# A change to a kernel

A Trainium2 kernel in raw Bass. Each change is traced through the code before it is run; then its result is given, and at the end why.

## The inputs

From the reference program:

~~~python
D_MODEL = 1024
BATCH = 1
SEQ = 256
DEPTH = 2
HEAD_DIM = 64
A_HEADS = 8
A_KV_HEADS = 2
B_GROUPS = ((128, 1), (512, 4), (2048, 16))
B_HEADS_PER_GROUP = 4
B_HEADS = len(B_GROUPS) * B_HEADS_PER_GROUP
GRID_W = 64
ROPE_THETA = 10000.0
Q_BLOCK = 128
N_EXPERTS = 16
N_GROUPS = 4
EXPERTS_PER_GROUP = N_EXPERTS // N_GROUPS
TOP_K = 2
D_EXPERT = 256
LN_EPS = 1e-5
RMS_EPS = 1e-6
DN_ALPHA = (2.0 * DEPTH) ** 0.25
DN_BETA = (8.0 * DEPTH) ** -0.25
A_Q = A_HEADS * HEAD_DIM
A_KV = A_KV_HEADS * HEAD_DIM
B_W = B_HEADS * HEAD_DIM
B_OUT = B_HEADS_PER_GROUP * HEAD_DIM
N_IN = A_Q + 2 * A_KV + 3 * B_W + 2 * D_MODEL
IN_SPLITS = (A_Q, A_Q + A_KV, A_Q + 2 * A_KV, A_Q + 2 * A_KV + B_W,
             A_Q + 2 * A_KV + 2 * B_W, A_Q + 2 * A_KV + 3 * B_W)
CHUNK = 64
N_A_LAYERS = max(1, DEPTH // 2)
N_B_LAYERS = DEPTH - N_A_LAYERS
GLA_HEADS = 4
GLA_DK = D_MODEL // 2 // GLA_HEADS
GLA_DV = D_MODEL // GLA_HEADS
GLA_GATE_RANK = 16
GLA_GATE_TAU = 16.0
DIFF_HEADS = 8
def setup_inputs(seed=0):
    out = dict(first_inputs(seed))
    for name, value in second_inputs(seed + 1).items():
        if name != "x":
            out[name + "_2"] = value
    return out
def setup_inputs(seed=0):
    import zlib
    import numpy as np
    out = dict(_drawn_inputs(seed))
    spreads = {}
    factors = {'b_ada': 3.032,
     'q_norm_g': 8.0,
     'k_norm_g': 8.0,
     'a_b_gate_2': 4.058,
     'a_g_norm_2': 7.878,
     'b_lam_k1_2': 2.88,
     'b_lam_q2_2': 64.0,
     'b_lam_k2_2': 200.0,
     'b_g_sub_2': 22.014,
     'moe_b_group_2': 7.162,
     'moe_b_router_2': 8.0}
    for name, (base, spread) in spreads.items():
        noise = np.random.default_rng([zlib.crc32(name.encode()), seed]).standard_normal(out[name].shape)
        drawn = base * np.exp(spread * noise) if base else spread * noise
        out[name] = jnp.asarray(drawn.astype(out[name].dtype))
    for name, factor in factors.items():
        out[name] = (out[name] * factor).astype(out[name].dtype)
    return out
~~~

## The kernel

This version passes the check below. Parts that the changes do not touch are left out, as marked.

~~~python
import math
from contextlib import ExitStack
import numpy as np
import concourse.bass as bass
from concourse import mybir
F32 = mybir.dt.float32
F32R = mybir.dt.float32r
I32 = mybir.dt.int32
ALU = mybir.AluOpType
ACT = mybir.ActivationFunctionType
AX = mybir.AxisListType.X
P = 128
T = 256
TT = T // P
D = 1024
KD = D // P
DEPTH = 2
# ... lines 18 to 28 left out
DDV = 128
BUCKETS, MAX_DIST = 32, 128
ALPHA = (2.0 * DEPTH) ** 0.25
# ... lines 32 to 37 left out
W = 512
SLOT = 4096
RING = 3
ADA_SLOTS = 6 * D // W
IN_SLOTS = 6
GATE_SLOTS = 4
CAP = P // 2
# ... lines 45 to 48 left out
ADA_IN_MIXER = [[(0, n) for n in range(4, 10)] + [(1, n) for n in range(4)] + [(0, 10), (0, 11)],
                [(1, n) for n in range(4, ADA_SLOTS)]]
ADA_BEHIND_IN = [[0, 1, 1, 2, 2, 3, 4], [0, 1, 2, 3, 4]]
ADA_SUMMED_AFTER_IN = [[1, 2, 2, 3, 3, 4, 5], [1, 2, 3, 4, 5]]
ADA_AROUND_ROPE = [((1, 2), (3, 4), (5, 6)), ((1, 2), (3,), (4,))]
ATTENTION_SLOTS = [
    (("ada", 0), ("gate", 0), ("ada", 1), ("gate", 1), ("ada", 2), ("gate", 2), ("ada", 3), ("gate", 3), ("ada", 4)),
    (("ada", 0), ("gate", 0), ("ada", 1), ("gate", 1), ("ada", 2), ("gate", 2), ("gate", 3))]
# ... lines 57 to 62 stand in the diff
    [("ada_first", len(ADA_FIRST))]
    + [(f"{w}{l}", n) for l in range(DEPTH) for w, n in
     (("in", IN_SLOTS + len(ADA_BEHIND_IN[l])), *((f"{what}{i}_", 1) for what, i in ATTENTION_SLOTS[l]),
      ("pa", 1), ("pb", 1), ("out", 2), ("moe", MOE_SLOTS_1))]
    + [("gla_in", 6), ("gla_out", 2), ("moe2", MOE_SLOTS_2), ("v", 1), ("kvq", 1), ("kvq_rest", 3), ("v_rest", 1), ("diff_out", 2), ("moe3", MOE_SLOTS_2)]
):
    SLOTS[_name] = N_SLOTS
    N_SLOTS += _n
CONST = {}
N_CONST = 0
for _name, _n in (("ident", P), ("eps_ln", 1), ("eps_rms", 1), ("one", 1), ("cos", TT * 32), ("sin", TT * 32),
                  ("later", P), ("before", P), ("place", CAP), ("in_chunk", 2), ("visible", 3 * P),
                  ("behind", 16), ("fold", 32), ("bucket", W), ("dist0", TT * T), ("dist1", T), ("dist2", T),
                  ("spare", W)):
    CONST[_name] = (N_CONST, _n)
    N_CONST += _n
VECS = {}
N_VECS = 0
for _name, _n in (("qn0", HD), ("qn1", HD), ("kn0", HD), ("kn1", HD), ("router_bias", NE),
                  ("lq1", HD), ("lk1", HD), ("lq2", HD), ("lk2", HD), ("b_group0", 4),
                  ("b_router0", NE), ("b_group1", 4), ("b_router1", NE)):
    VECS[_name] = (N_VECS, _n)
    N_VECS += _n
N_EARLY_VECS = VECS["b_group0"][0]
COLS = {}
N_COLS = 0
for _name, _n in (("c", KD), ("router", KD * 32), *((f"mix{l}", 2 * KD) for l in range(DEPTH)),
                  *((f"b_ada{l}", 6 * KD) for l in range(DEPTH)), ("route0", KD * 32), ("route1", KD * 32), ("lr", KD * LR), ("g_sub", 1), ("g_norm", KD),
                  *((f"norm{i}", 2 * KD) for i in range(4))):
    COLS[_name] = (N_COLS, _n)
    N_COLS += _n
N_EARLY_COLS = COLS["route0"][0]
ROWS = {}
N_ROWS = 0
for _name, _n in (("ada0", W), ("ada1", W), ("gate2", W), ("b_gate", W), ("rel", DH)):
    ROWS[_name] = (N_ROWS, _n)
    N_ROWS += _n
def in_slot(l, b):
    return SLOTS[f"in{l}"] + b + sum(x < b for x in ADA_BEHIND_IN[l])
def ada_slot(l, i):
    b = ADA_BEHIND_IN[l][i]
    return in_slot(l, b) + 1 + i - ADA_BEHIND_IN[l].index(b)
def ada_index(l, i):
    return len(ADA_BEHIND_IN[l]) + i
def ada_before(l):
    return len(ADA_FIRST) + sum(len(ADA_IN_MIXER[i]) for i in range(l))
# ... lines 109 to 116 left out
    def made(self, sem):
        self.own[sem.name] = self.own.get(sem.name, 0) + 1
        return self.own[sem.name]
# ... lines 120 to 137 left out
def ring_order():
    banks, rounds, last = [], [], [-RING + b for b in range(RING)] + [None] * len(OPEN)
    for s in range(N_SLOTS):
        for b, spans in OPEN.items():
            inside = any(first <= s < end for first, end in spans)
            if inside and last[b] is None:
                last[b] = -N_SLOTS
            elif not inside:
                last[b] = None
        b = min((b for b in range(BANKS) if last[b] is not None), key=lambda i: last[i])
# ... lines 148 to 160 left out
def build(nc, x, consts, vecs, cols, rows, ln_vecs, stream, rel_rows, out):
    with ExitStack() as ctx:
        def sb(name, n, parts=P):
            return ctx.enter_context(nc.sbuf_tensor(name, [parts, n], F32))
        def sb_twin(name, n, parts=P):
            at = -(-nc.sbuf_base // 32) * 32
            return sb(name, n, parts), nc.alloc_sbuf_tensor_at(f"{name}_r", [parts, n], F32R, offset=at)
        def sem(name):
            return ctx.enter_context(nc.semaphore(name))
# ... lines 170 to 185 stand in the diff
        route = sb("route", 24 * TT * NE)
        comb_slot = sb("comb_slot", PAIRS)
        overflow = ctx.enter_context(nc.sbuf_tensor("overflow", [P, 1], I32))
        neg_max, exp_sum = sb("neg_max", 8), sb("exp_sum", 8)
        lam = sb("lam", 8)
        route_w = sb("route_w", KD * 32)
        row_sums = sb("row_sums", 8 * 32)
        token = sb("token", 8)
        scrap = sb("scrap", DEPTH * ADA_SLOTS + 2)
        warm = sb("warm", 24)
        area, area_r = sb_twin("area", 18432)
        ring.extend(area[:, 18432 - (i + 1) * SLOT:18432 - i * SLOT] for i in range(2))
        ring.append(cst[:, CONST["bucket"][0]:CONST["bucket"][0] + SLOT])
        ring.append(area[:, 1792:1792 + SLOT])
        ring.append(early[:, :])
# ... lines 201 to 204 left out
        def const(name):
            o, n = CONST[name]
            return cst[:, o:o + n]
        def vector_(name):
            o, n = VECS[name]
            return vec_early[:, o:o + n] if o < N_EARLY_VECS else vec[:, o - N_EARLY_VECS:o - N_EARLY_VECS + n]
        def col_at(o, n):
            return col_early[:, o:o + n] if o < N_EARLY_COLS else col[:, o - N_EARLY_COLS:o - N_EARLY_COLS + n]
# ... lines 213 to 251 left out
        Y_HI, Y_LO = (area_r[:, 7680 + D * i:7680 + D * (i + 1)].rearrange("p (a n) -> p a n", a=2) for i in range(2))
        PARTS = area[:, 9728:9728 + T]
        COMB = cut(2048, NE, T)
        ALL_GATE, ALL_UP = (mt_sb[:, D * i:D * (i + 1)].rearrange("p (k n) -> p k n", k=KD) for i in range(2))
        ALL_DOWN, ALL_SILU, ALL_ACT = xn_sb[:, 0:1024], xn_sb[:, 1024:1280], xn_sb[:, 1280:1536]
        GK, GV, GR = cut(0, TT, W), cut(1024, TT, D), cut(3072, TT, D)
# ... lines 258 to 263 left out
        QT2, KT2, V2 = cut(0, 2 * 4, T), cut(2048, 2 * 4, T), cut(4096, TT, D)
# ... lines 265 to 273 left out
        work = [ctx.enter_context(nc.psum_tensor(f"work{i}", [P, W], F32)) for i in range(4)]
        acc = [ctx.enter_context(nc.psum_tensor(f"acc{i}", [P, W], F32)) for i in range(4)]
# ... lines 276 to 282 left out
        first_loaded, inputs_loaded, tables_loaded, consts_set = (
            sem(n) for n in ("first_loaded", "inputs_loaded", "tables_loaded", "consts_set"))
        act_chain, dve_chain, pool_chain = sem("act_chain"), sem("dve_chain"), sem("pool_chain")
        ln_loaded, ln_used, rows_loaded = sem("ln_loaded"), sem("ln_used"), sem("rows_loaded")
        ada_ready, ada_used, silu_spread = (sem(n) for n in ("ada_ready", "ada_used", "silu_spread"))
# ... lines 288 to 327 left out
        block = ctx.enter_context(nc.Block())
# ... lines 329 to 333 left out
        def _(sp):
            sp.dma_start(col_early, cols[:, 0:N_EARLY_COLS]).then_inc(first_loaded, 16)
            sp.dma_start(cst[:, 0:N_EARLY], consts[:, 0:N_EARLY]).then_inc(first_loaded, 16)
            sp.dma_start(col[:, :], cols[:, N_EARLY_COLS:N_COLS]).then_inc(first_loaded, 16)
# ... lines 338 to 341 left out
            for s in range(RING, N_SLOTS):
# ... lines 343 to 345 left out
                elif first_of_span(s) and b == RING + 4:
                    sp.wait_ge(k_decayed, 1)
                elif first_of_span(s):
                    sp.wait_ge(acc_filled, 4 * (2 * sum(s >= SLOTS[name] for name in MOE_NAMES) - 1))
                if nth_round(s) > 1:
                    sp.wait_ge(slot_used[b], nth_round(s) - 1)
                sp.dma_start(ring[b][:, :], stream[s, :, :]).then_inc(slot_loaded[b], 16)
            for t in range(TT):
                sp.wait_ge(out_ready, t + 1)
                sp.dma_start(out[t * P:(t + 1) * P, :], X[:, t, :]).then_inc(out_stored, 16)
            sp.wait_ge(out_stored, 16 * TT)
        @block.gpsimd
        def _(pool):
            pool.memset(ones[:, :], 1.0).then_inc(consts_set, 1)
            pool.memset(silu_wide[:, :], 0.0).then_inc(consts_set, 1)
            def load_ln(n):
                if n:
                    pool.wait_ge(ln_used, n)
                pool.dma_start(LNV, bass.AP(ln_vecs.tensor, n * 2 * D, [[0, P], [D, 2], [1, D]]))\
# ... lines 365 to 370 stand in the diff
                .then_inc(tables_loaded, 16)
            pool.dma_start(cst[:, N_EARLY:CONST["spare"][0]], consts[:, N_EARLY:CONST["spare"][0]]).then_inc(tables_loaded, 16)
            load_ln(0)
            n_chain, n_done = [0], [0]
            def ada(l, i):
                s = SLOTS[f"ada{i}_{l}"]
                n = ada_before(l) + ada_index(l, i)
                pool.wait_ge(slot_loaded[RING_BANK[s]], 16 * nth_round(s))
                a = ada_acc[:, (n % 2) * W:(n % 2 + 1) * W]
                w = slot(s)[:, :]
                by_k = w.rearrange("p (k n) -> p k n", k=KD)
                pool.tensor_tensor(by_k, by_k, silu_c[:, :, None].to_broadcast([P, KD, W]), ALU.mult).then_inc(pool_chain, 1)
                for half in (SLOT // 2, SLOT // 4):
                    pool.wait_ge(pool_chain, n_chain[0] + 1)
                    n_chain[0] += 1
                    pool.tensor_tensor(w[:, 0:half], w[:, 0:half], w[:, half:2 * half], ALU.add).then_inc(pool_chain, 1)
                n_chain[0] += 1
                pool.wait_ge(pool_chain, n_chain[0])
                pool.wait_ge(ada_used, n - 1)
                pool.tensor_tensor(a, w[:, 0:W], w[:, W:2 * W], ALU.add).then_inc(ada_by_pool, 1)
                n_done[0] += 1
                pool.wait_ge(ada_by_pool, n_done[0])
                pool.memset(scrap[:, n:n + 1], 0.0).then_inc(slot_used[RING_BANK[s]], 1)
            def low_part(number):
                pool.wait_ge(x_hi_ready, TT * number + 1)
                pool.tensor_tensor(X_LO[:, 0, :], XN[:, 0, :], X_HI[:, 0, :], ALU.subtract).then_inc(x_lo_ready, 1)
            pool.wait_ge(act_chain, 1)
            for l in range(DEPTH):
                for i in range(ADA_BY_DVE[l], len(ADA_IN_MIXER[l]) - len(ADA_BEHIND_IN[l])):
                    ada(l, i)
# ... lines 401 to 420 left out
        def _(pe):
# ... lines 422 to 425 left out
            pe.wait_ge(consts_set, 2)
# ... lines 427 to 430 left out
            def natural(dst, src, w, c0, n, t, last=None, ks=range(KD)):
# ... lines 432 to 435 left out
                if last is not None:
                    ins.then_inc(last, 1)
            def natural_by_parity(dst, w, c0, n, r, last=None):
# ... lines 439 to 441 left out
                if last is not None:
                    ins.then_inc(last, 1)
            def flipped(dst, src, w, c0, last=None, ks=KD, k0=0, n=P):
# ... lines 445 to 447 left out
                if last is not None:
# ... lines 449 to 488 left out
            def release(s):
                if J.j >= 4:
                    pe.wait_ge(bank_drained[(J.j) % 4], nth(J.j - 4))
                pe.matmul(work[J.j % 4][0:1, 0:1], ones[:, 0:1], ones[:, 0:1], start=True, stop=True)\
                    .then_inc(slot_used[RING_BANK[s]], 1)
            def project_out(name, src, ready, sum_rows=False):
                for t in range(TT):
                    for n in range(2):
# ... lines 497 to 503 left out
                        else:
                            natural(acc[2 * n + t][:, :], src, w, 0, W, t, acc_filled)
                            if sum_rows and n == 0:
                                j, bank, filled = begin()
                                pe.wait_ge(rows_split, C.seen(rows_split))
                                pe.matmul(bank[:, 0:4 * 32], ones[:, :], PB[0][:, 1024:1152], start=True, stop=True).then_inc(filled, 1)
# ... lines 510 to 522 left out
            def route_logits(n, ready, between=None):
# ... lines 524 to 528 left out
                if between is not None:
# ... lines 530 to 533 left out
            def moe(number, fc):
# ... lines 535 to 543 left out
                pe.matmul(bank[:, NE:2 * NE], ones[:, :], chosen[:, 0, :], start=False, stop=True)
                pe.matmul(bank[:, 2 * NE:3 * NE], ones[:, :], chosen[:, 0, :], start=True, stop=False)
                pe.matmul(bank[:, 2 * NE:3 * NE], ones[:, :], chosen[:, 1, :], start=False, stop=True).then_inc(counted, 1)
                if number < DEPTH:
                    pe.wait_ge(late_drained, len(ADA_LATE) * (number + 1))
                def gather(double, kk, bank):
                    pe.wait_ge(sel_ready, 4 * number + double + 1)
                    for k in range(2):
                        c = (2 * kk + k) * P
                        for n, (x_part, t) in enumerate((x_part, t) for x_part in (X_HI, X_LO) for t in range(TT)):
# ... lines 554 to 563 left out
                def up(p):
# ... lines 565 to 572 left out
                    for q in range(fc):
# ... lines 574 to 580 left out
                        for kk in range(ks):
# ... lines 582 to 586 left out
                            for half in range(2 * fc * P // W):
                                for e in range(2):
                                    at = (p % 2 * 2 + e) * CAP
                                    ins = pe.matmul(banks[half][e * CAP:(e + 1) * CAP, :], tokens[:, k, at:at + CAP],
                                                    w[:, kk, e, half * W:(half + 1) * W], start=k == 0, stop=k == KD - 1)
                        ins.then_inc(slot_used[RING_BANK[s]], 1)
                def spread_places(b):
                    for i in range(2):
                        for t in range(TT):
                            at = (2 * b + i) * 2 * CAP
                            ins = pe.transpose(work[3][:, i * T + t * P:i * T + (t + 1) * P],
                                               SEL_F[:, t, at:at + 2 * CAP], ident)
# ... lines 599 to 610 left out
                def scatter(p, ns=range(2)):
                    for n in ns:
                        pe.wait_ge(y_lo_ready, 2 * (before_pairs + p) + n + 1)
                        for t in range(TT):
                            for part in (Y_HI, Y_LO):
                                ins = pe.matmul(acc[2 * n + t][:, :], BACK[:, p, t * P:(t + 1) * P], part[:, n, :],
                                                start=p == 0 and part is Y_HI, stop=p == PAIRS - 1 and part is Y_LO)
# ... lines 618 to 648 left out
                def all_tokens():
# ... lines 650 to 671 left out
                    with pe.Fori(0, PAIRS * steps) as i:
                        pe.wait_ge(rest["loaded"], i * (16 * (2 * fc + 1)) + 16 * (2 * fc + 1))
                        for half, w in enumerate((ALL_GATE, ALL_UP)):
# ... lines 675 to 724 left out
                    ins = pe.matmul(bank[g:g + 32, :], silu_wide[:, 32 * k:32 * (k + 1)], w[:, k, :],
                                    start=k < 4, stop=k >= 4)
                ins.then_inc(filled, 1)
                return i
            ada_done = [0]
            def ada_sums(l, n, bank, filled):
# ... lines 731 to 737 stand in the diff
                    for c in range(4):
                        ins = pe.matmul(bank[:, c:c + 1], a[:, c * P:(c + 1) * P], ones[:, 0:1], start=True, stop=True)
                ins.then_inc(filled, 1)
            def ada_finish(l, n, parts):
                pe.wait_ge(fill_drained[parts % 3], parts // 3 + 1)
                i, bank, filled = fill()
                ada_sums(l, n, bank, filled)
            def ada_late(l):
                for i, n in enumerate(ADA_LATE):
                    pe.wait_ge(ada_by_pool, C.seen(ada_by_pool))
                    ada_sums(l, n, LATE_BANKS[i], late_filled)
            def ada_after_in(l, b):
                for (layer, n), at in zip(ADA_IN_MIXER[l], ADA_SUMMED_AFTER_IN[l]):
                    if at != b:
                        continue
                    pe.wait_ge(ada_ready, C.seen(ada_ready))
                    j, bank, filled = begin()
                    ada_sums(layer, n, bank, filled)
            pe.wait_ge(rows_split, C.seen(rows_split))
            pe.matmul(work[0][:, 0:4 * 32], ones[:, :], area[:, 512:640], start=True, stop=True).then_inc(rows_ready, 1)
# ... lines 758 to 771 left out
            for l in range(DEPTH):
# ... lines 773 to 776 left out
                for b in range(IN_SLOTS):
# ... lines 778 to 789 left out
                    elif b == 0:
                        for t in range(TT):
                            one_natural(s, 0, W, t, last_use=t == 1)
                    elif b == 5:
# ... lines 794 to 797 left out
                    elif l and b == 1:
                        two_flipped(s, T, last_use=True)
                    elif b in (1, 4):
# ... lines 801 to 806 left out
                            else:
                                natural_by_parity(bank[:, t * T:(t + 1) * T], w, T, T, t, filled if t else None)
                        if b == 1:
                            two_flipped(s, T, last_use=True)
                        else:
                            release(s)
                    else:
# ... lines 814 to 820 stand in the diff
                    w = weights(s)
                    j, bank, filled = fill()
                    flipped(bank[:, 0:T], HT, w, i % 2 * T)
                    flipped(bank[:, T:2 * T], HT, w, i % 2 * T + P, filled)
                def ada_end(step):
                    if step < ADA_AT_STEP[l]:
                        done = ada_ready if step < ADA_BY_DVE[l] else ada_by_pool
                        pe.wait_ge(done, C.seen(done))
                        i, bank, filled = fill()
                        ada_sums(*ADA_IN_MIXER[l][ada_index(l, step)], bank, filled)
# ... lines 831 to 849 left out
                def values(v, p, first, last, diagonal=False):
                    bank = acc[3]
                    for kt in range(TT):
                        at, n = (kt * P, P) if diagonal else (0, T)
                        for e in range(2):
                            pe.matmul(bank[HD * e:HD * (e + 1), at:at + n], v[e][:, kt, :], p[e][:, kt, :],
                                      start=first and kt == 0, stop=False)
                        for e in range(2):
                            ins = pe.matmul(bank[HD * e:HD * (e + 1), T + at:T + at + n], ones[:, 0:HD], p[e][:, kt, :],
# ... lines 859 to 950 left out
                wb = slot(sbb)[:, 0:2 * D].rearrange("p (k n) -> p k n", k=2)
# ... lines 952 to 969 left out
            pe.matmul(bank[0:DH, :], rows_("rel", BUCKETS), cst[0:BUCKETS, CONST["bucket"][0]:CONST["bucket"][0] + W],
# ... lines 971 to 982 left out
            for t in range(TT):
                j, bank, filled = begin()
                pe.matmul(bank[:, :], LRT[:, t * P:(t + 1) * P], rows_("gate2", LR), start=True, stop=False)
                pe.matmul(bank[:, :], ones[0:1, :], rows_("b_gate", 1), start=False, stop=True).then_inc(filled, 1)
# ... lines 987 to 1104 left out
            def values_diff(p):
                j, bank, filled = begin()
                for e in range(2):
                    h = 2 * p + e
                    for qt in range(TT):
                        for kt in range(qt + 1):
                            o, at = (e * TT + qt) * DDV, (kt + qt) * P
# ... lines 1112 to 1205 left out
        def _(act):
# ... lines 1207 to 1211 left out
            act.wait_ge(consts_set, 2)
# ... lines 1213 to 1227 left out
            def table_for(func):
                at = warms[0]
# ... lines 1230 to 1288 left out
            def moe(number, fc, func, scale, shift):
# ... lines 1290 to 1321 left out
                def all_tokens():
# ... lines 1323 to 1333 left out
                    with act.Fori(0, PAIRS) as i:
                        for step in range(steps):
# ... lines 1336 to 1344 left out
                            act.dma_start(ALL_DOWN, w[:, o:o + D]).then_inc(rest["loaded"], 16)
# ... lines 1346 to 1366 left out
            def ada_out(l, n, bank, drained, count):
                part, half = n // 2, n % 2
                if part % 3 == 2:
                    act.activation(GAIN[:, part // 3, half * W:half * W + T], bank[:, 0:T], ACT.Copy).then_inc(ada_used, 1)
# ... lines 1371 to 1376 left out
                for c in range(4):
                    ins = act.activation(mod_col[:, o + c:o + c + 1], bank[:, c:c + 1], ACT.Identity,
                                         bias=col_at(b + 4 * n + c, 1))
                    if c == 0:
                        ins.then_inc(ada_used, 1)
# ... lines 1382 to 1386 left out
            def ada_after_in(l, b):
                for (layer, n), at in zip(ADA_IN_MIXER[l], ADA_SUMMED_AFTER_IN[l]):
# ... lines 1389 to 1392 left out
                    ada_out(layer, n, work[j % 4], bank_drained[j % 4], nth(j))
# ... lines 1394 to 1547 left out
            def take_o(t):
                act.wait_ge(o_ready, t + 1)
                act.activation(XN[:, t, 0:W], acc[2][:, :], ACT.Copy)
                act.activation(XN[:, t, W:D], acc[3][:, :], ACT.Copy).then_inc(o_taken, 1)
# ... lines 1552 to 1642 left out
        def _(dve):
# ... lines 1644 to 1647 left out
            dve.wait_ge(consts_set, 2)
# ... lines 1649 to 1668 left out
            def normalised(t):
                for n in range(2):
                    part = slice(n * W, (n + 1) * W)
                    dve.tensor_scalar(XN[:, t, part], X[:, t, part], mean_var[:, 2 * t:2 * t + 1], rstd[:, t:t + 1],
                                      ALU.subtract, ALU.mult).then_inc(xn_ready, 1)
                    C.made(xn_ready)
                dve.wait_ge(xn_ready, C.own[xn_ready.name])
            def full_norm(t):
                dve.scalar_tensor_tensor(XN[:, t, :], X[:, t, :], mean_var[:, 2 * t:2 * t + 1], LNV[:, 0, :],
                                         ALU.subtract, ALU.mult).then_inc(dve_chain, 1)
                dve.wait_ge(dve_chain, C.made(dve_chain))
                take_root(t)
                done = ln_used if t else dve_chain
                dve.scalar_tensor_tensor(X[:, t, :], XN[:, t, :], rstd[:, t:t + 1], LNV[:, 1, :],
                                         ALU.mult, ALU.add).then_inc(done, 1)
                dve.wait_ge(done, C.made(done))
            def row_norm(t):
                if t == 0:
                    dve.wait_ge(ln_loaded, C.seen(ln_loaded, 16))
                dve.scalar_tensor_tensor(X[:, t, :], X[:, t, :], mean_var[:, 2 * t:2 * t + 1], LNV[:, 0, :],
                                         ALU.subtract, ALU.mult).then_inc(dve_chain, 1)
                dve.wait_ge(dve_chain, C.made(dve_chain))
                done = ln_used if t else dve_chain
                dve.scalar_tensor_tensor(X[:, t, :], X[:, t, :], rstd[:, t:t + 1], LNV[:, 1, :],
                                         ALU.mult, ALU.add).then_inc(done, 1)
                dve.wait_ge(done, C.made(done))
            def residual_part(b, gain, order, summed=None):
                n, t = b // 2, b % 2
                dve.wait_ge(acc_filled, acc_seen[0] + order.index(b) + 1)
                xs = X[:, t, n * W:(n + 1) * W]
                if gain is None:
                    dve.scalar_tensor_tensor(xs, xs, ALPHA, acc[b][:, :], ALU.mult, ALU.add).then_inc(acc_drained, 1)
                    dve.wait_ge(acc_drained, C.made(acc_drained))
                else:
# ... lines 1703 to 1705 left out
                    done = dve_chain if summed is None else summed
                    dve.scalar_tensor_tensor(xs, xs, ALPHA, tmp, ALU.mult, ALU.add).then_inc(done, 1)
                    dve.wait_ge(done, C.made(done))
# ... lines 1709 to 1767 left out
            def rows_to_route(number, gain):
                two, n = gain is not None, 20 if gain is None else NE
                order = (0, 2, 1, 3)
                first = 0 if two else 4 + 2 * (number - DEPTH)
                for t in range(TT):
# ... lines 1773 to 1784 left out
                    if two:
                        if t == 0:
                            dve.wait_ge(ln_loaded, C.seen(ln_loaded, 16))
                        after(dve.scalar_tensor_tensor(XN[:, t, :], X[:, t, :], m1, LNV[:, 0, :], ALU.subtract, ALU.mult))
# ... lines 1789 to 1792 left out
                        done = ln_used if t else dve_chain
                        dve.scalar_tensor_tensor(X[:, t, :], XN[:, t, :], r1, LNV[:, 1, :], ALU.mult, ALU.add).then_inc(done, 1)
                        dve.wait_ge(done, C.made(done))
# ... lines 1796 to 1798 left out
                        after(dve.scalar_tensor_tensor(term, row(0, n), back, row(2, n), ALU.mult, ALU.add))
                    after(dve.tensor_scalar(drop, m1, -1.0, None, ALU.mult))
                    if two:
                        after(dve.scalar_tensor_tensor(term, row(1, n), drop, term, ALU.mult, ALU.add))
# ... lines 1803 to 1808 left out
                for t in range(TT):
                    term, logits = ROW_TERM[:, t * n:(t + 1) * n], LOGITS[:, t * n:(t + 1) * n]
                    dve.wait_ge(logits_summed, TT * number + t + 1)
                    if two:
                        after(dve.scalar_tensor_tensor(term, work[1 + t][:, 0:n], token[:, t:t + 1], term, ALU.mult, ALU.add))
                    else:
                        after(dve.tensor_tensor(term, work[1 + t][:, 0:n], term, ALU.add))
                    ins = dve.scalar_tensor_tensor(logits, term, rstd[:, t:t + 1], shift, ALU.mult, ALU.add)
                ins.then_inc(logits_made, 1)
                dve.wait_ge(logits_made, C.made(logits_made))
            def low_part(number):
                dve.wait_ge(x_hi_ready, TT * (number + 1))
                dve.tensor_tensor(X_LO[:, 1, :], XN[:, 1, :], X_HI[:, 1, :], ALU.subtract).then_inc(x_lo_ready, 1)
# ... lines 1822 to 1825 left out
            def ranks(dst, src, a):
                lead = route[:, 14 * 32:14 * 32 + a * 16].rearrange("p (a i j) -> p a i j", a=a, i=4)
                behind = const("behind").rearrange("p (i j) -> p i j", i=4)
                dve.tensor_tensor(lead, src[:, :, None, :].to_broadcast([P, a, 4, 4]), src[:, :, :, None].to_broadcast([P, a, 4, 4]),
                                  ALU.subtract).then_inc(dve_chain, 1)
# ... lines 1831 to 1833 left out
                dve.tensor_reduce(dst, lead, AX, ALU.add).then_inc(dve_chain, 1)
# ... lines 1835 to 1844 left out
            def combine(scores, divisor):
# ... lines 1846 to 1849 left out
                dve.tensor_reduce(top, share, AX, ALU.add).then_inc(dve_chain, 1)
                dve.wait_ge(dve_chain, C.made(dve_chain))
                if divisor is not None:
# ... lines 1853 to 1858 left out
            def route_first(l):
# ... lines 1860 to 1863 left out
                dve.tensor_tensor(sel, scores, bias[:, None, :].to_broadcast([P, TT, NE]), ALU.add).then_inc(dve_chain, 1)
# ... lines 1865 to 1869 left out
                dve.tensor_reduce(best.rearrange("p t g -> p (t g)"), by_group(two), AX, ALU.add).then_inc(dve_chain, 1)
# ... lines 1871 to 1877 left out
            def route_second(l):
                logits = LOGITS.rearrange("p (t n) -> p t n", t=TT)
                rank = rt(5)
                dve.tensor_tensor(gl, logits[:, :, 0:4], vector_(f"b_group{l}")[:, None, :].to_broadcast([P, TT, 4]),
                                         ALU.add).then_inc(dve_chain, 1)
                dve.wait_ge(dve_chain, C.made(dve_chain))
                dve.tensor_tensor(el, logits[:, :, 4:20],
                                         vector_(f"b_router{l}")[:, None, :].to_broadcast([P, TT, NE]), ALU.add).then_inc(dve_chain, 1)
# ... lines 1886 to 1888 left out
            def before_exps():
                dve.tensor_reduce(top_g, gl, AX, ALU.max).then_inc(dve_chain, 1)
                dve.wait_ge(dve_chain, C.made(dve_chain))
                dve.tensor_tensor(ex[:, :, 0:4], gl, top_g[:, :, None].to_broadcast([P, TT, 4]), ALU.subtract).then_inc(dve_chain, 1)
# ... lines 1893 to 1895 left out
                for t in range(TT):
                    ins = dve.tensor_tensor(ex[:, t, 4:20].rearrange("p (g e) -> p g e", g=4), el[:, t].rearrange("p (g e) -> p g e", g=4),
                                            top_e[:, t, :, None].to_broadcast([P, 4, 4]), ALU.subtract)
                ins.then_inc(logit_ready, 1)
                C.made(logit_ready)
            def combine_second():
                dve.wait_ge(exp_ready, C.seen(exp_ready))
                dve.tensor_reduce(top_g, ex[:, :, 0:4], AX, ALU.add).then_inc(dve_chain, 1)
                dve.wait_ge(dve_chain, C.made(dve_chain))
                combine(ex[:, :, 4:20], top_g)
            def experts(number, fc, scale, shift, before_combine, combine_now, between=()):
# ... lines 1907 to 1910 left out
                dve.scalar_tensor_tensor(place, work[2][:, 0:TT * NE].rearrange("p (t n) -> p t n", t=TT), 1.0, chosen,
                                         ALU.add, ALU.mult).then_inc(place_ready, 1)
# ... lines 1913 to 1921 left out
                def take_gathered(double, kk, bank, job):
                    dve.wait_ge(gathered, 16 * number + job + 1)
                    for k in range(2):
                        kd = 2 * kk + k
                        ins = dve.tensor_scalar(XG[double % 2][:, kd, :], bank[:, k * 4 * CAP:(k + 1) * 4 * CAP],
                                                scale[:, kd:kd + 1], shift[:, kd:kd + 1], ALU.mult, ALU.add)
# ... lines 1928 to 1951 left out
                def pair(p):
# ... lines 1953 to 1964 left out
                    for n in range(2):
                        dve.wait_ge(y_hi_ready, 2 * (before_pairs + p) + n + 1)
                        dve.tensor_tensor(Y_LO[:, n, :], banks[n][:, :], Y_HI[:, n, :], ALU.subtract).then_inc(y_lo_ready, 1)
                def all_tokens():
                    steps = 2 * fc
                    over_comb = rt(8)
                    for t in range(TT):
                        dve.tensor_tensor(XN[:, t, :], X_HI[:, t, :], X_LO[:, t, :], ALU.add).then_inc(rest["rest_ready"], 1)
# ... lines 1973 to 1986 left out
                    if p == 4:
                        dve.wait_ge(overflow_ready, C.own[overflow_ready.name])
                        over = dve.value_load(overflow[0:1, 0:1], min_val=0, max_val=1)
                    pair(p)
                    if between and 1 <= p <= TT:
                        between[p - 1]()
# ... lines 1993 to 1999 stand in the diff
                a = ada_acc[:, (n % 2) * W:(n % 2 + 1) * W]
                w = slot(s)[:, :].rearrange("p (k n) -> p k n", k=KD)
# ... lines 2002 to 2013 stand in the diff
            dve.wait_ge(inputs_loaded, 16 * N_INPUTS)
            for t in range(TT):
                stats(t, 0)
                stats(t, 1)
                moments(t)
            for t in range(TT):
                take_root(t)
                normalised(t)
            for l in range(DEPTH):
# ... lines 2023 to 2031 left out
                dve.tensor_reduce(std[:, 0:20], PB[0][:, 0:1280].rearrange("p (h d) -> p h d", d=HD), AX, ALU.add).then_inc(var_ready, 1)
# ... lines 2033 to 2038 left out
                for t in range(TT):
# ... lines 2040 to 2054 left out
                    for part in range(2):
                        c0, c1, op = (cos, sin, ALU.subtract) if part == 0 else (sin, cos, ALU.add)
# ... lines 2057 to 2062 left out
                        for dup in range(2):
                            last = t == 1 and part == 1 and dup == 1
                            done = qk_ready if last else dve_chain
                            dve.tensor_tensor(dst[:, 8 + dup:12:2, :, part], a[:, 8:10], b[:, 8:10], op).then_inc(done, 1)
                            dve.wait_ge(done, C.made(done))
# ... lines 2068 to 2079 left out
                def take_values(at):
# ... lines 2081 to 2083 left out
                    if at < 4:
                        dve.tensor_tensor(OUTT[:, at, :], acc[3][:, 0:T], INV, ALU.mult).then_inc(values_taken, 1)
                    else:
                        by_token = OUTT[:, at, :].rearrange("p (i r) -> p r i", r=2)
                        dve.tensor_tensor(by_token, acc[3][:, 0:T].rearrange("p (r i) -> p r i", r=2),
                                          INV.rearrange("p (r i) -> p r i", r=2), ALU.mult).then_inc(values_taken, 1)
                def scores_b(p, g):
                    dve.wait_ge(scores_ready, C.seen(scores_ready))
                    dist = const(f"dist{g}").rearrange("p (q k) -> p q k", q=TT)
                    for e in range(2):
                        ins = dve.scalar_tensor_tensor(PB_B[p][e][:, :, KEYS_B[g]], dist, -alibi_slope(4 * g + 2 * p + e),
                                                       work[e][:, 0:CONST[f"dist{g}"][1]].rearrange("p (q k) -> p q k", q=TT),
                                                       ALU.mult, ALU.add)
# ... lines 2097 to 2105 left out
                for i in range(ADA_BY_DVE[l]):
                    ada(SLOTS[f"ada{i}_{l}"], ada_before(l) + ada_index(l, i))
# ... lines 2108 to 2133 left out
                for c in range(KD):
# ... lines 2135 to 2140 left out
                    dve.tensor_tensor(MT[:, c, :], tmp[:, 0, :], tmp[:, 1, :], ALU.add).then_inc(mt_ready, 1)
# ... lines 2142 to 2148 left out
                residual_norm(1, "norm" if l < DEPTH - 1 else "columns")
            for t in range(TT):
                row_norm(t)
            for i in range(2):
                dve.tensor_tensor(TMP[:, 0:HD], vector_(f"lq{i + 1}"), vector_(f"lk{i + 1}"), ALU.mult).then_inc(dve_chain, 1)
                dve.wait_ge(dve_chain, C.made(dve_chain))
                done = lam_sums if i else dve_chain
                dve.tensor_reduce(lam[:, i:i + 1], TMP[:, 0:HD], AX, ALU.add).then_inc(done, 1)
                dve.wait_ge(done, C.made(done))
            dve.wait_ge(lam_exps, C.seen(lam_exps))
            dve.tensor_tensor(lam[:, 2:3], lam[:, 1:2], lam[:, 0:1], ALU.subtract).then_inc(dve_chain, 1)
            dve.wait_ge(dve_chain, C.made(dve_chain))
            dve.tensor_scalar(lam[:, 2:3], lam[:, 2:3], LAMBDA_INIT, None, ALU.subtract).then_inc(dve_chain, 1)
            dve.wait_ge(dve_chain, C.made(dve_chain))
            skip(4)
            for t in range(TT):
# ... lines 2165 to 2171 left out
                done = gate_abs if t else dve_chain
                dve.tensor_tensor(TMP[:, t * W:(t + 1) * W], TMP[:, t * W:(t + 1) * W], LOGA[:, t, :], ALU.subtract).then_inc(done, 1)
                dve.wait_ge(done, C.made(done))
            dve.wait_ge(gate_log, C.seen(gate_log))
            dve.tensor_tensor(LOGA.rearrange("p t n -> p (t n)"), LOGA.rearrange("p t n -> p (t n)"), TMP,
                                     ALU.subtract).then_inc(log_decay_ready, 1)
# ... lines 2178 to 2185 left out
            def grow(c):
# ... lines 2187 to 2189 left out
                for h in range(GH):
# ... lines 2191 to 2193 left out
                    else:
                        ins = dve.scalar_tensor_tensor(STATE[c][:, h, :], STATE[c - 1][:, h, :],
                                                       DECAY[:, h, c // 2, c % 2:c % 2 + 1], src, ALU.mult, ALU.add)
                ins.then_inc(state_ready, 1)
            def squares(t):
# ... lines 2199 to 2202 left out
                dve.tensor_reduce(std[:, t * GH:(t + 1) * GH], SQ, AX, ALU.add).then_inc(var_ready, 1)
# ... lines 2204 to 2231 left out
            rows = [lambda: row_norm(0), lambda: row_norm(1)]
            experts(2, F_2 // P, *norm_columns(1), before_exps, combine_second, rows)
# ... lines 2234 to 2237 left out
            for h in range(DH):
                dve.tensor_tensor(RELB[:, h, :], RELB[:, h, :], const("visible"), ALU.add).then_inc(dve_chain, 1)
                dve.wait_ge(dve_chain, C.made(dve_chain))
            skip(4)
            def scores_d(p, m):
                dve.wait_ge(scores_ready, C.seen(scores_ready))
                for e in range(2):
                    h = 2 * p + e
                    ins = dve.scalar_tensor_tensor(SB2[e][:, m * 3 * P:(m + 1) * 3 * P], acc[e][:, 0:3 * P], SCALE,
                                                   RELB[:, h, :], ALU.mult, ALU.add)
# ... lines 2248 to 2278 left out
            def squares_d(p, j, last):
# ... lines 2280 to 2283 left out
                done = var_ready if last else dve_chain
                dve.tensor_reduce(STD2[:, :, 2 * p:2 * p + 2], SQ2, AX, ALU.add).then_inc(done, 1)
                dve.wait_ge(done, C.made(done))
# ... lines 2287 to 2385 left out
def kernel(**inputs):
# ... lines 2387 to 2450 left out
    rows = np.zeros((32, N_ROWS), a["b_ada"].dtype)
# ... lines 2452 to 2473 left out
~~~

## The check

Each version is built for the chip and then run in the instruction-level simulator with its race detector on. The run must end, and the outputs must be finite and agree with the reference within bounds. A version can fail by a data race, a semaphore race, a deadlock, NaN or inf, wrong values, a read of memory that it has not written, or a refusal by the build. The simulator fills memory that was never written with NaN and refuses most reads of bytes that still belong to an earlier tile. The race detector takes semaphore waits and drains, with what follows from them, as order. Queue order serves between TensorE's matmuls and transposes, except in the row-tile case below; on another engine it does not order a compute instruction's write after an earlier compute instruction's read, whatever the distance. It also counts as data races, when nothing orders them, two engines on one PSUM bank and 32-partition quadrant, reads included; two matmuls from different row tiles of one tiling mode into one bank and quadrant; and two Pool instructions in which different Q7 cores both read or both write the same 16 partitions, the cores being counted from each operand's start partition. A wait on an engine's compute instruction covers its earlier compute instructions. Most reads of SBUF or PSUM bytes last written under another tensor's name are refused, padding included.

## Change 1, to the kernel above

~~~diff
--- before.py
+++ after.py
@@ -57,6 +57,7 @@
 ADA_AT_STEP = [3, 1]
 ADA_BY_DVE = [1, 0]
 ADA_LATE = [10, 11]
+ADA_SPLIT = [4, 5]
 SLOTS = {}
 N_SLOTS = 0
 for _name, _n in (
@@ -170,16 +171,19 @@
         ring = [sb(f"ring{i}", SLOT) for i in range(RING)]
         x_sb, ln_sb = (sb(n, 2 * D) for n in ("x_sb", "ln_sb"))
         (xn_sb, xn_r), (ht_sb, ht_r), (mt_sb, mt_r) = (sb_twin(n, 2 * D) for n in ("xn_sb", "ht_sb", "mt_sb"))
-        cst, vec, col = sb("cst", N_CONST + 2 * D), sb("vec", N_VECS - N_EARLY_VECS), sb("col", N_COLS - N_EARLY_COLS)
+        cst, cst_r = sb_twin("cst", N_CONST + 2 * D)
+        vec, col = sb("vec", N_VECS - N_EARLY_VECS), sb("col", N_COLS - N_EARLY_COLS)
         gain_sb = cst[:, N_CONST:N_CONST + 2 * D]
-        early = sb("early", SLOT)
+        early, early_r = sb_twin("early", SLOT)
         row, ada_acc = early[0:32, 0:N_ROWS], early[:, N_ROWS:N_ROWS + 2 * W]
         col_early = early[:, N_ROWS + 2 * W:N_ROWS + 2 * W + N_EARLY_COLS]
         vec_early = early[:, N_ROWS + 2 * W + N_EARLY_COLS:N_ROWS + 2 * W + N_EARLY_COLS + N_EARLY_VECS]
+        ada_lo = early_r[:, N_ROWS:N_ROWS + 2 * W]
+        ada_hi = cst_r[:, CONST["spare"][0]:CONST["spare"][0] + W]
         silu_wide = cst[:, CONST["spare"][0]:CONST["spare"][0] + KD * 32]
         mod_col = sb("mod_col", 4 * KD)
         silu_c = sb("silu_c", KD)
-        ones = sb("ones", P)
+        ones, ones_r = sb_twin("ones", P)
         stat = sb("stat", TT * 12)
         mean_var = sb("mean_var", TT * 2)
         std, rstd = sb("std", 32), sb("rstd", 32)
@@ -365,6 +369,9 @@
                     .then_inc(ln_loaded, 16)
             pool.wait_ge(slot_loaded[RING_BANK[3]], 16 * nth_round(3))
             pool.dma_start(row[:, :], rows).then_inc(rows_loaded, 16)
+            for i, n in enumerate(ADA_SPLIT):
+                at = 32 * (i + 1)
+                pool.dma_start(early[at:at + 1, 0:DEPTH * W], rows[n:n + 1, 0:DEPTH * W]).then_inc(rows_loaded, 16)
             pool.wait_ge(slot_loaded[RING_BANK[5]], 16 * nth_round(5))
             pool.dma_start(vec_early, bass.AP(vecs.tensor, 0, [[0, P], [1, N_EARLY_VECS]])).then_inc(tables_loaded, 16)
             pool.dma_start(vec[:, :], bass.AP(vecs.tensor, N_EARLY_VECS, [[0, P], [1, N_VECS - N_EARLY_VECS]]))\
@@ -731,7 +738,11 @@
                 a = ada_acc[:, (ada_done[0] % 2) * W:(ada_done[0] % 2 + 1) * W]
                 ada_done[0] += 1
                 bias, one_hot = rows_(f"ada{l}", ADA_SLOTS), cst[0:ADA_SLOTS, n:n + 1]
-                if (n // 2) % 3 == 2:
+                if n in ADA_SPLIT:
+                    lo = ada_lo[:, ((ada_done[0] - 1) % 2) * W:((ada_done[0] - 1) % 2 + 1) * W]
+                    pe.matmul(bank[:, :], ones_r[:, :], ada_hi[:, :], start=True, stop=False)
+                    ins = pe.matmul(bank[:, :], ones_r[:, :], lo, start=False, stop=True)
+                elif (n // 2) % 3 == 2:
                     pe.matmul(bank[:, :], ones[:, :], a, start=True, stop=False)
                     ins = pe.matmul(bank[:, :], one_hot.to_broadcast([ADA_SLOTS, P]), bias, start=False, stop=True)
                 else:
@@ -814,7 +825,7 @@
                         two_flipped(s, 0)
                         two_flipped(s, T, last_use=True)
                     if l == 0 and b == 1:
-                        pe.wait_ge(rows_loaded, 16)
+                        pe.wait_ge(rows_loaded, 16 * 3)
                     ada_after_in(l, b)
                 def gate(i):
                     s = SLOTS[f"gate{i // 2}_{l}"]
@@ -1993,7 +2004,7 @@
                 with dve.If(over == 1):
                     all_tokens()
             dve.wait_ge(act_chain, C.seen(act_chain))
-            def ada(s, n):
+            def ada(s, n, layer=None, split=None):
                 dve.wait_ge(slot_loaded[RING_BANK[s]], 16 * nth_round(s))
                 if n >= 2:
                     dve.wait_ge(ada_used, n - 1)
@@ -2002,12 +2013,23 @@
                 dve.tensor_scalar(a, w[:, 0, :], silu_c[:, 0:1], None, ALU.mult).then_inc(dve_chain, 1)
                 dve.wait_ge(dve_chain, C.made(dve_chain))
                 for k in range(1, KD):
-                    done = ada_ready if k == KD - 1 else dve_chain
+                    done = ada_ready if k == KD - 1 and split is None else dve_chain
                     dve.scalar_tensor_tensor(a, w[:, k, :], silu_c[:, k:k + 1], a, ALU.mult, ALU.add).then_inc(done, 1)
                     dve.wait_ge(done, C.made(done))
                 dve.memset(scrap[:, n:n + 1], 0.0).then_inc(slot_used[RING_BANK[s]], 1)
+                if split is not None:
+                    dve.wait_ge(rows_loaded, 16 * 3)
+                    at = 32 * (split + 1)
+                    dve.tensor_tensor(a[at:at + 1, :], a[at:at + 1, :], early[at:at + 1, layer * W:(layer + 1) * W], ALU.add)\
+                        .then_inc(dve_chain, 1)
+                    dve.wait_ge(dve_chain, C.made(dve_chain))
+                    dve.tensor_copy(ada_hi[:, :], a).then_inc(dve_chain, 1)
+                    dve.wait_ge(dve_chain, C.made(dve_chain))
+                    dve.tensor_tensor(ada_lo[:, (n % 2) * W:(n % 2 + 1) * W], a, ada_hi[:, :], ALU.subtract).then_inc(ada_ready, 1)
+                    dve.wait_ge(ada_ready, C.made(ada_ready))
             def ada_behind_in(l, i):
-                ada(ada_slot(l, i), ada_before(l) + i)
+                layer, piece = ADA_IN_MIXER[l][i]
+                ada(ada_slot(l, i), ada_before(l) + i, layer, ADA_SPLIT.index(piece) if piece in ADA_SPLIT else None)
             split_rows_second()
             dve.wait_ge(rows_ready, 1)
             dve.tensor_copy(row_sums[:, 4 * 32:8 * 32], work[0][:, 0:4 * 32])
~~~

### Trace

1. Hunks in order.
 a. `ADA_SPLIT = [4, 5]`: two slice indices.
 b. Allocations: `cst`, `early` and `ones` become twins, adding names `cst_r`, `early_r` and `ones_r` of dtype F32R on the same bytes. `ada_lo` is the `ada_acc` columns seen through `early_r`. `ada_hi` is the 512 "spare" columns seen through `cst_r`.
 c. Pool: two more DMAs into `early` rows 32 and 64, columns 0:1024, each adding 16 to `rows_loaded`.
 d. PE `ada_sums`: for n in `ADA_SPLIT`, two matmuls `ones_r` x `ada_hi` and `ones_r` x `lo`.
 e. PE wait on `rows_loaded` raised from 16 to 48.
 f. DVE `ada`: new parameters; `ada_ready` moved to the end for split slices; bias add, copy to `ada_hi`, subtract into `ada_lo`.
 g. `ada_behind_in` passes the layer and the split index.

2. Space. The twin calls `nc.alloc_sbuf_tensor_at(f"{name}_r", ..., offset=at)`, with `at` the base rounded up to 32. It puts a second name over the same bytes. Growth is zero, so no sum is needed.

3. Arithmetic of the split. `ADA_SPLIT.index(piece)` gives 0 for piece 4 and 1 for piece 5, so `at` is 32 or 64. The DMA loop writes row n of `rows` at `32 * (i + 1)`: piece 4 at partition 32, piece 5 at 64. Columns `layer * W:(layer + 1) * W` are `ada0` for layer 0 and `ada1` for layer 1, since ROWS begins with those two at 0 and 512. The bias is added to one partition only, and the ones matmul sums over 128 partitions, so it enters once. Both pieces have n // 2 = 2, the `part % 3 == 2` case, for which the old code also filled the whole `[P, W]` bank. hi + lo restores `a` up to rounding of lo. Values agree.

4. `rows_loaded` counts. Three DMAs of 16 give 48, and both printed waits ask for 48. No partial threshold remains in the printed lines, so an early completion of one DMA cannot satisfy either wait. Other `rows_loaded` waits, if any, are in omitted lines; the printed ones close.

5. Do the new bias rows collide with anything? `row` is `early[0:32, 0:N_ROWS]`; rows 32 and 64 in columns 0:1024 lie outside it and left of `ada_acc`, which starts at N_ROWS. The ring use of `early` (bank RING + 4) opens behind `k_decayed`, in the later part. The DVE operands `a[at]` and `early[at]` start on the same partition, hence the same quadrant, as the vector engine page asks. Legal.

6. Same-engine order in DVE `ada`. The last accumulate goes to `dve_chain` and is waited for; then add, wait, copy, wait, subtract, wait. Each dependent pair has a semaphore. The subtract writes `ada_lo` over the bytes it reads as `a`, at equal addresses element for element. `a` is read under `early`, under which it was last written. PE reads `lo` under `early_r`, under which the subtract wrote it. The parity agrees: `(ada_done[0] - 1) % 2` follows n % 2 if `ada_done` counts every slice, as it does in the line for `a`. Names match here.

7. Is the single `ada_hi` safe between slices 4 and 5? With n the running index, `ada` waits `dve.wait_ge(ada_used, n - 1)`, which covers indices up to n - 2. That protects the two-deep `ada_acc`, but `ada_hi` has one copy. Piece 4 is index n0 = `ada_before(0)`, and piece 5 is n0 + 1, which waits for `ada_used >= n0`, meaning indices up to n0 - 1. Piece 4's own reading is not covered. The other link is the slot wait. `ADA_BEHIND_IN[0]` starts 0, 1, so piece 5's slot follows the slot of input block 1; its ring bank was freed by an older slot, on a plain three-bank rotation the one of input block 0. The PE reads piece 4's `ada_hi` only at `ADA_SUMMED_AFTER_IN[0][0] = 1`, after block 1. Neither printed wait orders `dve.tensor_copy(ada_hi[:, :], a)` of piece 5 behind the PE's `ada_hi` read for piece 4. The calls of `ada_behind_in` stand in omitted lines, where a DVE wait might lie between; on the printed lines this is a probable write-after-read race.

8. Does `ada_hi` also meet `silu_wide`? Both start at `CONST["spare"][0]`; `silu_wide` covers 256 of the 512 columns. The PE reads it for the first slices. Piece 4 waits for `ada_used >= n0 - 1`, leaving the last first slice uncovered, unless its partial matmuls were issued before an earlier slice's sum (TensorE completes in order). Those lines are omitted, so this stays open.

9. Who writes `ones_r`? The matmuls read `ones_r[:, :]` as the stationary operand. The printed writer is `pool.memset(ones[:, :], 1.0).then_inc(consts_set, 1)`, under the name `ones`. The name `ones_r` first exists in this diff, and no hunk writes through it; no unprinted line of the old kernel can know the name. The bytes are therefore last written under `ones` and read under `ones_r`. The check says that most reads of bytes last written under another tensor's name are refused. `ada_hi` and `ada_lo` were written through their own twins, which shows the pattern that `ones_r` misses. The order is fine (`consts_set` 2), but the name is not. This happens on every schedule, at piece 4 of layer 0 after input block 1.

10. Operand legality of the new matmuls. Both operands are F32R, output is 512 fp32 columns in one bank, K = M = 128, `start=True` then `stop=True`. That fits the PSUM rules: one bank, first flag on the first matmul. Whether the builder objects to an F32R operand whose producer wrote plain F32 the Trainium skill does not say; 1.0 itself needs no rounding.

11. Weighing. The read of `ones_r` under a name nobody wrote is certain, and it comes at the first split slice, before piece 5 can be summed. The `ada_hi` write-after-read race of step 7 is probable but partly hangs on omitted lines, as does the `silu_wide` overlap. The forecast is a refused read of `ones_r`, with a race on `ada_hi` as the second candidate.

Verdict before the run: it reads memory that it has not written, or goes out of bounds (chance of passing: 6 in 100).

### Result

The version read memory that it had not written, or went out of bounds.

~~~text
RuntimeError: Attempt to read data for sbuf tensor ones_r_54 (id: 26) accessed memory that's potentially conflicting with
  - ones (line 165, 
~~~

## Trying a fix

Step 9 found it: the message's `ones_r_54` (id 26) is the matmul operand, and `ones`, line 165, the conflicting name; the text is cut there. `ones` stays in use; here `ones_r` gets its own bytes. Steps 7 and 8 need separate `ada_hi` halves outside `silu_wide`.

~~~diff
--- before.py
+++ after.py
@@ -180,9 +180,10 @@
         vec_early = early[:, N_ROWS + 2 * W + N_EARLY_COLS:N_ROWS + 2 * W + N_EARLY_COLS + N_EARLY_VECS]
         ada_lo = early_r[:, N_ROWS:N_ROWS + 2 * W]
-        ada_hi = cst_r[:, CONST["spare"][0]:CONST["spare"][0] + W]
+        ada_hi = cst_r[:, N_CONST + D:N_CONST + 2 * D]
         silu_wide = cst[:, CONST["spare"][0]:CONST["spare"][0] + KD * 32]
         mod_col = sb("mod_col", 4 * KD)
         silu_c = sb("silu_c", KD)
-        ones, ones_r = sb_twin("ones", P)
+        ones = sb("ones", P)
+        ones_r = ctx.enter_context(nc.sbuf_tensor("ones_r", [P, P], F32R))
         stat = sb("stat", TT * 12)
         mean_var = sb("mean_var", TT * 2)
@@ -741,5 +742,6 @@
                 if n in ADA_SPLIT:
                     lo = ada_lo[:, ((ada_done[0] - 1) % 2) * W:((ada_done[0] - 1) % 2 + 1) * W]
-                    pe.matmul(bank[:, :], ones_r[:, :], ada_hi[:, :], start=True, stop=False)
+                    at = ADA_SPLIT.index(n) * W
+                    pe.matmul(bank[:, :], ones_r[:, :], ada_hi[:, at:at + W], start=True, stop=False)
                     ins = pe.matmul(bank[:, :], ones_r[:, :], lo, start=False, stop=True)
                 elif (n // 2) % 3 == 2:
@@ -1658,4 +1660,5 @@
             dve.wait_ge(first_loaded, 16 * N_FIRST)
             dve.wait_ge(consts_set, 2)
+            dve.tensor_copy(ones_r[:, :], ones[:, :])
             def skip(n):
                 for _ in range(n):
@@ -2024,7 +2027,8 @@
                         .then_inc(dve_chain, 1)
                     dve.wait_ge(dve_chain, C.made(dve_chain))
-                    dve.tensor_copy(ada_hi[:, :], a).then_inc(dve_chain, 1)
+                    hi = ada_hi[:, split * W:(split + 1) * W]
+                    dve.tensor_copy(hi, a).then_inc(dve_chain, 1)
                     dve.wait_ge(dve_chain, C.made(dve_chain))
-                    dve.tensor_tensor(ada_lo[:, (n % 2) * W:(n % 2 + 1) * W], a, ada_hi[:, :], ALU.subtract).then_inc(ada_ready, 1)
+                    dve.tensor_tensor(ada_lo[:, (n % 2) * W:(n % 2 + 1) * W], a, hi, ALU.subtract).then_inc(ada_ready, 1)
                     dve.wait_ge(ada_ready, C.made(ada_ready))
             def ada_behind_in(l, i):
~~~

`ones_r` is now filled by a Vector copy under its own name, before the `ada_ready` increment that PE awaits. It costs 512 bytes per partition; the printed allocations leave likely over 1 KiB. `ada_hi` moves to the second gain half, which slices 10 and 11 fill only later, with one half per split slice. Risks are an unprinted early use of that half, and name or order faults not reached before. Chance of passing: 66 in 100.

The patched version passed the check.

The run confirms that the refusal is gone, and nothing about a chip, where it was not run. The patch removes the refusal at the cost of 512 bytes per partition and one Vector copy. For `ones_r` it only quiets the check: PE multiplies by the same 1.0 as before. No run tested the `ada_hi` move alone. "need separate" is too strong: steps 7 and 8 left both hazards open, and a wait on `ada_used` before the copy could order step 7's. That slices 10 and 11 fill those bytes is a guess at left-out `GAIN` lines.

## Why change 1 failed

The check gives the rule: most reads of bytes last written under another tensor's name are refused. Before the change `ones` had one name, used by the memset and every printed read. `ada_hi` and `ada_lo` meet the rule, since DVE writes them through `cst_r` and `early_r`.

Only the checker objects: the bytes hold 1.0, and `pe.wait_ge(consts_set, 2)` stands before the PE's work, so a chip would read the intended value (not run).

The trace in hindsight. The forecast was right. Step 9 decided it, by asking who writes `ones_r` and finding only the memset under `ones`.

Step 7's "probable write-after-read race" rested on left-out calls of `ada_behind_in`, and its talk of the slot's bank on an assumed "plain three-bank rotation". The refusal stopped the run, so no race was reported. The patched version gives each split slice its own half of `ada_hi`, so the reuse between slices 4 and 5 is not in it. Whether the race would have been reported is not run.

Step 8's `silu_wide` overlap is not in the patched version either: it moves `ada_hi` out of the "spare" columns. Step 10's F32R operand whose producer wrote plain F32 is not in it either, because the patched version fills `ones_r` by a Vector copy with F32R output.

To carry over. When a change gives an existing buffer a second tensor name by aliasing, check for each read, under the old name or the new, that the last writer of those bytes used that same name. A constant set once under the old name is the easy one to miss.
